# A change to a kernel

A Trainium2 kernel in raw Bass. Each change is traced through the code before it is run; then its result is given, and at the end why.

## The inputs

From the reference program:

~~~python
D_MODEL = 1024
BATCH = 1
SEQ = 256
DEPTH = 1
MEM_LEN = 256
HEAD_DIM = 64
N_HEADS = D_MODEL // HEAD_DIM
N_KV_GROUPS = 4
HEADS_PER_GROUP = N_HEADS // N_KV_GROUPS
CMP_BLOCK = 32
CMP_STRIDE = 16
SEL_BLOCK = 64
SEL_TOP_N = 16
WINDOW = 512
Q_BLOCK = 128
SEL_Q_CHUNK = 16
CONV_CH = D_MODEL
CONV_WIDTH = 31
X_HEADS = 4
X_HEAD_DIM = D_MODEL // X_HEADS
D_FF = int(math.ceil(8 * D_MODEL / 3 / 256)) * 256
REL_BUCKETS = 32
REL_MAX_DIST = 128
EPS = 1e-6
SPLIT_SIZES = (
    2 * CONV_CH,
    N_HEADS * HEAD_DIM,
    N_KV_GROUPS * HEAD_DIM,
    N_KV_GROUPS * HEAD_DIM,
    N_KV_GROUPS * HEAD_DIM,
    N_KV_GROUPS * HEAD_DIM,
    N_KV_GROUPS * HEAD_DIM,
    N_KV_GROUPS * HEAD_DIM,
    3 * N_HEADS,
    D_MODEL,
    D_MODEL,
)
N_IN = sum(SPLIT_SIZES)
SPLIT_POINTS = tuple(int(v) for v in np.cumsum(SPLIT_SIZES)[:-1])
D_MIX = D_MODEL
D_A = D_MIX // 2
D_B = D_MIX - D_A
A_GROUPS = 8
A_GROUP_DIM = D_A // A_GROUPS
CHUNK = 128
B_HEADS = 8
N_KEYS = 128
def setup_inputs(seed=0):
    out = dict(first_inputs(seed))
    for name, value in second_inputs(seed + 1).items():
        if name != "x":
            out[name + "_2"] = value
    return out
def setup_inputs(seed=0):
    import zlib
    import numpy as np
    out = dict(_drawn_inputs(seed))
    spreads = {}
    factors = {'norm_mix_g': 3.104,
     'conv_ln_g': 2.726,
     'norm_x_g': 6.649,
     'ln_v_g_2': 10.55,
     'ln_v_b_2': 9.861,
     'b_spatial_2': 10.412,
     'out_norm_a_g_2': 10.774,
     'out_norm_b_g_2': 10.305,
     'norm2_g_2': 9.936,
     'final_norm_g_2': 8.178,
     'conv_dw_b': 3.234,
     'conv_ln_b': 4.726,
     'norm_ffn_g': 4.305}
    for name, (base, spread) in spreads.items():
        noise = np.random.default_rng([zlib.crc32(name.encode()), seed]).standard_normal(out[name].shape)
        drawn = base * np.exp(spread * noise) if base else spread * noise
        out[name] = __import__('jax').numpy.asarray(drawn.astype(out[name].dtype))
    for name, factor in factors.items():
        out[name] = (out[name] * factor).astype(out[name].dtype)
    return out
~~~

## The kernel

This version passes the check below. Parts that the changes do not touch are left out, as marked.

~~~python
from contextlib import ExitStack
import math
import numpy as np
import concourse.bass as bass
from concourse import mybir
F32 = mybir.dt.float32
F32R = mybir.dt.float32r
BF16 = mybir.dt.bfloat16
U32 = mybir.dt.uint32
ALU = mybir.AluOpType
ACT = mybir.ActivationFunctionType
AX = mybir.AxisListType.X
P = 128
S = 256
TT = S // P
D = 1024
KC = D // P
# ... lines 18 to 21 left out
G, R, HD = 4, 4, 64
NH = G * R
# ... lines 24 to 34 left out
STAGES = [("xk", 8), ("uconv", 16), ("kc", 2), ("vc", 2), ("q", 8), ("ks", 2), ("kw", 2), ("gates", 1), ("v", 4),
          ("gattn", 8), ("gconv", 8), ("xv", 8), ("pwout", 16), ("xq", 8), ("xo", 8),
# ... lines 37 to 44 left out
def build(nc, stream, xT_d, memT_d, cols_d, dw_d, onehot_d, relb_d, pos_d, w1_d, w2_d, ident_d, iota_d,
          lnv_d, rope_d, wsT_d, bs_d, lc_d, skT_d, fg_d, out_d):
    ctx = ExitStack()
    with ctx:
# ... lines 49 to 52 left out
        raw = sb("ring_raw", [P, RING, D])
        w_hi = sb("ring_hi", [P, RING, D], F32R)
        w_lo = sb("ring_lo", [P, RING, D], F32R)
# ... lines 56 to 71 left out
        def at(offset, *dims):
            n = int(np.prod(dims))
            v = arena[:, offset:offset + n]
            if len(dims) == 2:
                v = v.rearrange("p (a b) -> p a b", a=dims[0])
            elif len(dims) == 3:
                v = v.rearrange("p (a b c) -> p a b c", a=dims[0], b=dims[1])
            elif len(dims) == 4:
                v = v.rearrange("p (a b c d) -> p a b c d", a=dims[0], b=dims[1], c=dims[2])
            return v
        xT = at(0, KC, S)
        hf = at(2048, KC, S)
# ... lines 84 to 89 left out
        gatt = at(15360, KC, S)
        bias = at(17408, NH, 384)
        mem2 = at(17408, KC, S)
        w1 = at(13312, 2, CMP_BLOCK // 2, HD)
        z = [at(15360, G + 1, S), at(29936, G + 1, S)]
        kx = at(23552, KC, S)
        vx = at(25600, TT, D)
        vconv = at(27648, KC, CONV_W - 1 + S)
        prob = at(29936, 2, 800)
        dw = at(31536, KC, CONV_W)
        w2 = at(31784, 2, P)
        cmid = at(32040, 2, G * NCMP)
        posterm = at(32160, 2)
        kcmp = at(32164, 2 * NCMP)
        gates = at(32194, 3, NH, TT)
        gates_by_row = act2[0:3 * NH, 0, :]
        vcmp = at(32290, 2, P)
        mean2 = at(32546, KC, 2)
# ... lines 108 to 114 stand in the diff
        pT = at(4096, 2, 2, 512)
        xprob = at(29936, 2, 512)
        xpT = at(4096, 2, 512)
        ua, va = at(6144, TT, 512), at(7168, TT, 512)
        q2, k2, v2 = (at(8192 + 1024 * n, TT, 512) for n in range(3))
        wsT = at(11264, 8, P)
        lnv = at(12288, 2, 512)
        rope = at(13312, TT, 2, 32)
        bs = at(13440, 8)
        stat = at(13448, 32)
        qk2T = at(13824, 2, 4, S)
        lc = at(15872, TT, S)
        mix = at(16384, 2, TT, 512)
        tmpA = at(18432, TT, 512)
        tmpB = at(19456, TT, 512)
        prob2 = at(20480, 2, 512)
        pT2 = at(21504, 8, 512)
        rinv8 = at(13480, 8, 2)
# ... lines 133 to 155 left out
        fin = at(0, TT, D)
        fsq = at(2048, TT, D)
        fg = hot[:].rearrange("p q t i -> p (q t i)")
        bank = [ctx.enter_context(nc.psum_tensor(f"bank{b}", [P, 512], F32)) for b in range(8)]
        bias_d = nc.dram_tensor("bias_rows", [NH, 512], F32, kind="Internal")
        landed = [sem(f"unit_landed{s}") for s in range(RING)]
        hi_ready = sem("hi_ready")
        first_half_hi, first_half_lo = sem("first_half_hi"), sem("first_half_lo")
        lo_ready, pool_lo = sem("lo_ready"), sem("pool_lo")
        unit_done = sem("unit_done")
# ... lines 166 to 235 left out
        wout2_bank = sem("wout2_bank")
        ffn_bank = sem("ffn_bank")
        sk_s = sem("sk_s")
        routed = sem("routed")
        route_t = sem("route_t")
        c_exp = sem("c_exp")
        c_sub = sem("c_sub")
        steps_built = sem("steps_built")
        tile_act = sem("tile_act")
        hot_built = sem("hot_built")
        hot_ready = sem("hot_ready")
        wall_ps = sem("wall_ps")
        ehid_hi = sem("ehid_hi")
        ehid_ready = sem("ehid_ready")
        fin_bank, fin_sq = sem("fin_bank"), sem("fin_sq")
        fin_out = sem("fin_out")
        fg_in = sem("fg_in")
# ... lines 253 to 260 stand in the diff
        READY = [KC * (k + 1 - sum(f < k for f in FROM_PSUM)) for k in range(12)]
        (N_MIX, N_X, N_FFN, N_2, N_PEER) = range(5)
        SQUARED = [1 + KC * (k - 1) for k in range(6)]
        RELEASED = {O_MIX: 0, O_XV: KC - 1, O_EXP: 2 * (KC - 1)}
        uses, filled, base = [0] * 8, {}, {}
        def pwout_unit(kind, n):
            return U["pwout"] + PWOUT.index((kind, n))
        def emptied(eng, name):
            b, n = filled[name]
            eng.wait_ge(bank_free[b], n)
        block = ctx.enter_context(nc.Block())
        @block.sync
        def _(sp):
            def load(u, slot, guarded):
                if guarded:
                    sp.wait_ge(lo_ready, u - RING + 1)
                src = stream[u] if isinstance(u, int) else stream[bass.ds(u, 1)].rearrange("a p n -> p (a n)")
                sp.dma_start(raw[:, slot, :], src).then_inc(landed[slot], 16)
            for half in range(2):
                c = slice(half * KC // 2, (half + 1) * KC // 2)
                sp.dma_start(hf[:, c, :], memT_d[:, c, :]).then_inc(mem_in[half], 16)
# ... lines 282 to 292 left out
                sp.dma_start(out_d[t * P:(t + 1) * P, :], fin[:, t, :]).then_inc(stored, 16)
            sp.wait_ge(stored, 16 * TT)
        @block.tensor
        def _(pe):
            def take(b, name=None):
                if uses[b]:
                    pe.wait_ge(bank_free[b], uses[b])
                uses[b] += 1
                if name is not None:
                    filled[name] = (b, uses[b])
            def drained(*banks):
                for b in banks:
                    pe.wait_ge(bank_free[b], uses[b])
            def unit(u):
                pe.wait_ge(lo_ready, u + 1)
            def three(out, wh, wl, xh, xl, start, stop, **kw):
                pe.matmul(out, wh, xh, start=start, stop=False, **kw)
                pe.matmul(out, wh, xl, start=False, stop=False, **kw)
# ... lines 311 to 322 stand in the diff
                    unit(u)
                else:
                    pe.wait_ge(first_half_lo, 1)
                take(b, name)
                for c in range(KC):
                    c0 = slice(c * P, (c + 1) * P)
                    if u == 0 and c == KC // 2:
                        unit(u)
                    if first is not None:
                        chunk_ready(first, c)
                    m = three(bank[b][:, 0:S], w_hi[:, s, c0], w_lo[:, s, c0], a_hi[:, c, :], a_lo[:, c, :],
                              c == 0, c == KC - 1)
                    if last and c < KC - 1:
                        m.then_inc(opnd_used, 1)
                m.then_inc(unit_done, 1)
            def chunk_of(u, b, c):
                c0 = slice(c * P, (c + 1) * P)
                m = three(bank[b][:, 0:S], w_hi[:, u % RING, c0], w_lo[:, u % RING, c0], a_hi[:, c, :], a_lo[:, c, :],
                          c == 0, c == KC - 1)
                if c == KC - 1:
                    m.then_inc(unit_done, 1)
            def project_two(u, banks, first):
                unit(u)
                unit(u + 1)
# ... lines 347 to 357 left out
            def row_unit(u0, j, b, first=None):
                s = (u0 + j) % RING
                unit(u0 + j)
                for k in range(2):
# ... lines 362 to 365 left out
                    for t in range(TT):
                        t0 = slice(t * P, (t + 1) * P)
                        o = bank[b + t][:, :]
                        pe.matmul(o, a_hi[:, c, t0], w_hi[:, s, n0], start=c == 0, stop=False)
                        pe.matmul(o, a_hi[:, c, t0], w_lo[:, s, n0], start=False, stop=False)
                        m = pe.matmul(o, a_lo[:, c, t0], w_hi[:, s, n0], start=False, stop=c == KC - 1)
                m.then_inc(unit_done, 1)
# ... lines 373 to 397 left out
            for n in range(8):
                project_cols(U["xk"] + n, 4 + cj % 4, ("xk", n), O_MEM if n == 0 else None, last=n == 7)
                cj += 1
                if n == 2:
                    pe.wait_ge(onehot_in, 32)
                    take(2, "brow")
                    pe.matmul(bank[2][0:NH, :], relb[0:32], onehot[0:32], start=True, stop=True).then_inc(brow_done, 1)
# ... lines 405 to 407 left out
            for n in range(2):
                take(4 + (cj + n) % 4, ("uconv", n))
            project_two(U["uconv"], (4 + cj % 4, 4 + (cj + 1) % 4), O_MIX)
            cj += 2
            for name in ("uconv", "kc", "vc", "q", "ks", "kw"):
                for n in range(2 if name == "uconv" else 0, dict(STAGES)[name]):
                    project_cols(U[name] + n, 4 + cj % 4, (name, n))
# ... lines 415 to 426 left out
            project_cols(U["gates"], 4, ("gates", "rows"))
# ... lines 428 to 480 left out
                            pe.matmul(o[r, kt * P:S], vrows[:, kt, v0], pT[:, hh % 2, b, n], start=b == 0 and kt == 0, stop=False,
                                      skip_group_check=True)
                for hh in both:
                    c, r, g, gp = head(hh)
                    pe.matmul(o[r, 0:S], vcmp[0:NCMP, gp, r], pT[0:NCMP, hh % 2, :, 384:512], start=False, stop=True,
                              skip_group_check=True).then_inc(attended, 1)
            for t in range(TT):
                take(6 + t, ("v", t))
            row_unit(U["v"], 0, 6)
            nsa_scores(0)
            row_unit(U["v"], 1, 6)
            emptied(pe, ("gates", "rows"))
            take(5, ("gates", "turned"))
            for t in range(TT):
                m = pe.transpose(bank[5][:, t * S:t * S + 3 * NH], gates_by_row[:, t * P:(t + 1) * P], ident[0:3 * NH, 0:3 * NH])
            m.then_inc(branch_gates, 1)
            for j in range(2, 4):
# ... lines 498 to 507 stand in the diff
                    unit(u)
                    take(7, ("gate", n))
                for c in range(half * KC // 2, (half + 1) * KC // 2):
                    c0 = slice(c * P, (c + 1) * P)
                    m = three(bank[7][:, 0:S], w_hi[:, s, c0], w_lo[:, s, c0], a_hi[:, c, :], a_lo[:, c, :], c == 0, c == KC - 1)
                    if n == 2 * KC - 1 and c < KC - 1:
                        m.then_inc(opnd_used, 1)
                if half:
                    m.then_inc(unit_done, 1)
            gate_slot(0)
            for pair in range(NH // 2):
                nsa_transposes(2 * pair)
                if pair + 1 < NH // 2:
                    nsa_scores(pair + 1)
                gate_half(2 * pair + 1, 0)
                nsa_transposes(2 * pair + 1)
                gate_half(2 * pair + 1, 1)
                nsa_values(pair)
                if pair + 1 < NH // 2:
# ... lines 527 to 536 left out
            for c in range(KC):
                pe.wait_ge(conv_sq, c + 1)
                m = pe.matmul(bank[1][:, 0:S], ones[:], hf[:, c, :], start=c == 0, stop=c == KC - 1)
# ... lines 540 to 544 left out
            def rows_out(u, n, xh, xl, name, landed_bank):
                unit(u)
# ... lines 547 to 549 left out
                for c in range(KC):
                    c0 = slice(c * P, (c + 1) * P)
                    m = three(bank[c // 2][:, (c % 2) * S:(c % 2 + 1) * S], w_hi[:, u % RING, c0], w_lo[:, u % RING, c0],
# ... lines 553 to 555 left out
                m.then_inc(unit_done, 1)
            for kind, n in PWOUT:
                u = pwout_unit(kind, n)
                if kind == 0:
                    project_cols(u, 4 + (n + 2) % 4, ("pw", n), O_CONV if n == 0 else None)
# ... lines 561 to 563 left out
            def x_query(n):
                project_cols(U["xq"] + n, (4, 5, 0, 1, 4, 5, 4, 5)[n], ("xq", n))
# ... lines 566 to 626 left out
            def ffn_up(u, slot, b, free):
# ... lines 628 to 630 left out
                for c in range(KC):
                    c0 = slice(c * P, (c + 1) * P)
                    m = three(bank[b][:, 0:S], w_hi[:, slot, c0], w_lo[:, slot, c0], a_hi[:, c, :], a_lo[:, c, :],
                              c == 0, c == KC - 1)
                m.then_inc(unit_done, 1)
            def ffn_down(u, slot, f, par, first=False, last=False):
                pe.wait_ge(lo_ready, u + 1)
                pe.wait_ge(hid_ready, f + 1)
                for c in range(KC):
                    c0 = slice(c * P, (c + 1) * P)
                    m = three(bank[c // 2][:, (c % 2) * S:(c % 2 + 1) * S], w_hi[:, slot, c0], w_lo[:, slot, c0],
# ... lines 642 to 644 left out
                m.then_inc(unit_done, 1)
# ... lines 646 to 783 left out
            for n in range(2 * PH):
                if n >= 2:
                    project_cols(U["wq2"] + n, 4 + n % 2, ("wq2", n), last=n == 2 * PH - 1)
# ... lines 787 to 804 left out
            def expert_up(u, slot, b, free, first=None):
                pe.wait_ge(lo_ready, u + 1)
                pe.wait_ge(bank_free[b], free)
                for c in range(KC):
# ... lines 809 to 811 left out
                    m = three(bank[b][:, 0:S], w_hi[:, slot, c0], w_lo[:, slot, c0], a_hi[:, c, :], a_lo[:, c, :],
                              c == 0, c == KC - 1)
                m.then_inc(unit_done, 1)
# ... lines 815 to 851 left out
            def expert_down(u, slot, n, par, last=False):
                pe.wait_ge(lo_ready, u + 1)
                pe.wait_ge(ehid_ready, n + 1)
                for t in range(TT):
                    t0 = slice(t * P, (t + 1) * P)
                    for half in range(2):
                        n0 = slice(half * 512, (half + 1) * 512)
                        o = bank[2 * t + half][:, :]
                        pe.matmul(o, h_hi[:, par, t0], w_hi[:, slot, n0], start=False, stop=False, skip_group_check=True)
                        pe.matmul(o, h_hi[:, par, t0], w_lo[:, slot, n0], start=False, stop=False, skip_group_check=True)
                        m = pe.matmul(o, h_lo[:, par, t0], w_hi[:, slot, n0], start=False, stop=last, skip_group_check=True)
                    if last and t == 0:
                        m.then_inc(fin_bank, 1)
                m.then_inc(unit_done, 1)
# ... lines 866 to 872 left out
        def _(pool):
# ... lines 874 to 880 left out
            pool.memset(ones[:], 1.0 / D).then_inc(init, 1)
# ... lines 882 to 887 left out
            pool.dma_start(bias_d.ap(), brow[0:NH]).then_inc(brow_out, 16)
# ... lines 889 to 892 left out
            def shared_lo(u):
                s, c = u % RING, slice(SHARE, D)
                pool.wait_ge(hi_ready, u + 1)
                pool.tensor_tensor(w_lo[:, s, c], raw[:, s, c], w_hi[:, s, c].bitcast(F32), ALU.subtract).then_inc(pool_lo, 1)
# ... lines 897 to 900 left out
            pool.dma_start(w2[HD:P, 1, 0:HD], w2_d[1]).then_inc(w1_in, 16)
            for kv in range(2):
                pool.dma_start(z[kv][0:HD, G, 0:CMP_BLOCK], pos_d[kv]).then_inc(w1_in, 16)
                pool.dma_start(z[kv][HD:P, G, 0:CMP_BLOCK - 1], pos_d[kv][:, 1:CMP_BLOCK]).then_inc(w1_in, 16)
            for u in SHARED[:4]:
                shared_lo(u)
            for kv, (name, src) in enumerate((("kc", kcT), ("vc", vcT))):
                for j in range(2):
                    emptied(pool, (name, j))
                for odd in range(2):
                    r = slice(odd * HD, (odd + 1) * HD)
                    pool.dma_start(z[kv][0:HD, odd:G:2, :], src[r, :, :]).then_inc(z_in[kv], 16)
                    pool.dma_start(z[kv][HD:P, odd:G:2, 0:S - 1], src[r, :, 1:S]).then_inc(z_in[kv], 16)
            bias_rows(1)
            for kv in range(2):
                pool.wait_ge(unit_done, U["uconv"] + 14 + 3 * kv)
                pool.dma_start(w1[:, kv, :, :].rearrange("p a b -> p (a b)"), w1_d[kv]).then_inc(w1_in, 16)
            for u in SHARED[4:7]:
# ... lines 919 to 925 stand in the diff
                        for t in range(TT):
                            n0, n1 = [(0, P), (P, 384)][t] if b < 2 else (t * NCMP, (t + 1) * NCMP)
# ... lines 928 to 933 stand in the diff
                if s and hh // 2 + 2 < NH // 2:
                    bias_rows(hh // 2 + 2)
                for pair, after_head in enumerate((1, 3, 9)):
                    if hh == after_head:
                        pool.wait_ge(taps, 2 * (CONV_W - 1) * (pair + 1))
                        if pair == 0:
                            pool.tensor_tensor(csum, cacc[:, 0, :], cacc[:, 1, :], ALU.add).then_inc(csum_seq, 1)
                        else:
                            pool.wait_ge(csum_seq, 2 * pair - 1)
                            pool.tensor_tensor(csum, csum, cacc[:, 2 * pair, :], ALU.add).then_inc(csum_seq, 1)
                            pool.wait_ge(csum_seq, 2 * pair)
                            pool.tensor_tensor(csum, csum, cacc[:, 2 * pair + 1, :], ALU.add).then_inc(csum_seq, 1)
            for h in range(XH):
                pool.wait_ge(xs_rinv, h + 1)
                emptied(pool, ("xs", h))
                for t in range(TT):
                    v = xprob[:, h % 2, t * S:(t + 1) * S]
                    ins = pool.tensor_scalar(v, v, rinv[:, h % 2, t:t + 1], 1.0, ALU.mult, ALU.mult)
                ins.then_inc(xs_scaled, 1)
            pool.wait_ge(norm_sum, 3)
            for dst, src in ((wsT, wsT_d), (rope, rope_d), (bs, bs_d), (lc, lc_d), (skT, skT_d), (iota, iota_d)):
                pool.dma_start(dst, src).then_inc(const2_in, 16)
# ... lines 956 to 964 left out
            pool.wait_ge(col_sum, 2)
            pool.tensor_copy(steps, iota[:, 0:TOPK].unsqueeze(2).to_broadcast([P, TOPK, P])).then_inc(steps_built, 1)
            for t in range(TT):
                emptied(pool, ("route", t))
            for n in range(BLOCKS):
                q = n % 2
                if n >= 2:
                    pool.wait_ge(wall_ps, n - 1)
                for j in range(TB):
                    token = slice(n * TB + j, n * TB + j + 1)
                    ins = pool.tensor_scalar(hot[:, q, j, :], iota_k[:], routeT[:, 1, token], None, ALU.is_equal)
                ins.then_inc(hot_built, 1)
            pool.wait_ge(wall_ps, BLOCKS)
            pool.dma_start(fg, fg_d.to_broadcast([P, D])).then_inc(fg_in, 16)
        @block.scalar
        def _(act):
            rounded, seq = [0], [0]
            def hi(u, slot):
# ... lines 983 to 990 stand in the diff
                rounded[0] = max(rounded[0], n)
            def after(ins):
                ins.then_inc(act_seq, 1)
                seq[0] += 1
                act.wait_ge(act_seq, seq[0])
            def from_unit(u):
                hi_to(u + RING)
                act.wait_ge(unit_done, u + 1)
            def copy_cols(name, n, dst, scale=1.0, func=ACT.Copy):
                from_unit(U[name] + n)
                b, _ = filled[(name, n)]
                act.activation(dst, bank[b][:, 0:S], func, scale=scale).then_inc(bank_free[b], 1)
            def copy_rows(name, first, dst, scale=1.0, func=ACT.Copy):
                from_unit(first + 3)
                for t in range(TT):
                    b, _ = filled[(name, t)]
                    act.activation(dst[t], bank[b][:, :], func, scale=scale).then_inc(bank_free[b], 1)
            def norm(k, b=3):
# ... lines 1009 to 1019 left out
            def operand(k, source, ready):
                hi_to(FIRST_USE[k] + RING - 2)
                for c in range(KC):
                    if c < KC - 1:
                        act.wait_ge(opnd_used, RELEASED[k] + c + 1)
                    else:
                        act.wait_ge(unit_done, FIRST_USE[k])
                    ready(c)
                    act.activation(a_hi[:, c, :], source(c), ACT.Copy).then_inc(opnd_hi, 1)
                hi_to(FIRST_USE[k] + RING - 1)
            def normed_operand(k, n):
                operand(k, lambda c: hf[:, c, :], lambda c: act.wait_ge(norm_out, KC * n + c + 1))
# ... lines 1032 to 1034 left out
            for half in range(2):
                act.wait_ge(mem_in[half], 16)
                for c in range(half * KC // 2, (half + 1) * KC // 2):
                    act.activation(a_hi[:, c, :], hf[:, c, :], ACT.Copy).then_inc(opnd_hi, 1)
                if half == 0:
                    act.wait_ge(landed[0], 16)
                    act.activation(w_hi[:, 0, 0:D // 2], raw[:, 0, 0:D // 2], ACT.Copy).then_inc(first_half_hi, 1)
                    act.activation(w_hi[:, 0, D // 2:D], raw[:, 0, D // 2:D], ACT.Copy).then_inc(hi_ready, 1)
# ... lines 1043 to 1045 left out
            for j in range(8):
# ... lines 1047 to 1052 left out
                if j == 2:
                    act.wait_ge(brow_done, 1)
                    act.activation(brow[0:NH, S:2 * S], bank[2][0:NH, 0:S], ACT.Copy).then_inc(bank_free[2], 1)
# ... lines 1056 to 1063 left out
            for j in range(KC):
                from_unit(U["uconv"] + 2 * j + 1)
                if j >= 2:
                    emptied(act, ("uconv", 2 * (j - 2)))
                b, _ = filled[("uconv", 2 * j + 1)]
                act.activation(act2[:, j % 2, :], bank[b][:, 0:S], ACT.Sigmoid).then_inc(bank_free[b], 1)
                if j:
                    emptied(act, ("uconv", 2 * (j - 1)))
                    first_tap(j - 1)
            for name, dst in (("kc", kcT), ("vc", vcT)):
                for j in range(2):
                    if (name, j) == ("kc", 1):
                        emptied(act, ("uconv", 2 * (KC - 1)))
                        first_tap(KC - 1)
                    copy_cols(name, j, dst[:, j, :])
            for j in range(8):
                copy_cols("q", j, qT[:, j, :], scale=HD ** -0.5)
            for name, dst in (("ks", ksT), ("kw", kwT)):
                for j in range(2):
                    copy_cols(name, j, dst[:, j, :])
            hi_to(U["gates"] + RING)
            for kv in range(2):
                act.wait_ge(cmp_h, kv + 1)
                r = slice(kv * HD, (kv + 1) * HD)
                after(act.activation(posterm[r, kv:kv + 1], bank[kv][r, G * NCMP:G * NCMP + 1], ACT.Copy))
# ... lines 1089 to 1091 left out
            for odd in range(2):
                r = slice(odd * HD, (odd + 1) * HD)
                k4 = bank[2][r, 0:G * NCMP].rearrange("p (a o n) -> p a o n", a=2, o=2)[:, :, odd, :]
                ins = act.activation(kcmp[r, :].rearrange("p (a n) -> p a n", a=2), k4, ACT.Copy)
            ins.then_inc(bank_free[2], 1)
            act.wait_ge(cmp_o, 2)
            act.activation(vcmp[0:NCMP], bank[3][0:NCMP, 0:2 * P].rearrange("p (a b) -> p a b", a=2), ACT.Copy)\
# ... lines 1099 to 1111 left out
            act.activation(gates_by_row, bank[b][0:3 * NH, 0:S], ACT.Sigmoid).then_inc(bank_free[b], 1)
# ... lines 1113 to 1116 left out
            for t in range(TT):
                ins = act.activation(gates[:, :, :, t], bank[b][:, t * S:t * S + 3 * NH].rearrange("p (b h) -> p b h", b=3), ACT.Copy)
# ... lines 1119 to 1122 left out
            def gate_copy(n, b=7):
                act.wait_ge(unit_done, U["gattn"] + n + 1)
                dst = gatt[:, n, :] if n < KC else gcon[:, n - KC, :]
                act.activation(dst, bank[b][:, 0:S], ACT.Copy).then_inc(bank_free[b], 1)
            def probs_out(hh):
# ... lines 1128 to 1131 left out
                for b in range(2):
                    act.activation(pT[:, s, b, :], bank[4 + b][:, :], ACT.Copy).then_inc(bank_free[4 + b], 1)
            def nsa_out(pair):
                act.wait_ge(attended, 2 * pair + 2)
                b, _ = filled[("o", pair)]
                act.activation(qT[:, pair, :], bank[b][:, 0:S], ACT.Copy).then_inc(bank_free[b], 1)
            for pair in range(NH // 2):
# ... lines 1139 to 1142 left out
                hi_to(U["gattn"] + 2 * pair + 1 + RING)
                if pair + 1 < NH // 2:
                    nsa_exp(2 * pair + 2, range(2))
                probs_out(2 * pair + 1)
                if pair + 1 == NH // 2:
                    operand(O_XV, lambda c: mem2[:, c, :], lambda c: act.wait_ge(mem2_in, 16))
                gate_copy(2 * pair + 1)
                if pair + 1 < NH // 2:
                    nsa_exp(2 * pair + 2, range(2, 6))
                    nsa_exp(2 * pair + 3)
                hi_to(U["gattn"] + 2 * pair + 2 + RING)
            nsa_out(NH // 2 - 1)
            hi_to(U["xv"] + RING)
            emptied(act, ("gate", 15))
# ... lines 1157 to 1159 left out
            for c in range(KC):
                act.wait_ge(conv_cent, c + 1)
                act.activation(hf[:, c, :], cacc[:, c, :], ACT.Square).then_inc(conv_sq, 1)
# ... lines 1163 to 1166 left out
            for c in range(KC):
                act.wait_ge(conv_ln, c + 1)
                act.activation(sq[:, c, :], hf[:, c, :], ACT.Silu, bias=cols[:, CONV_LNB, c:c + 1]).then_inc(conv_act, 1)
            copy_rows("xv0", U["xv"], [vx[:, t, 0:512] for t in range(TT)])
            for j in range(4):
                if j < 3:
                    hi_to(U["xv"] + 4 + j + RING)
                act.wait_ge(unit_done, U["xv"] + 4 + j + 1)
                for c in (2 * j, 2 * j + 1):
                    act.wait_ge(conv_act, c + 1)
                    act.activation(a_hi[:, c, :], sq[:, c, :], ACT.Copy).then_inc(opnd_hi, 1)
            copy_rows("xv1", U["xv"] + 4, [vx[:, t, 512:1024] for t in range(TT)])
            for i, (kind, n) in enumerate(PWOUT):
                hi_to(U["pwout"] + i + RING)
                if kind == 1 and n + 2 < KC or i == 1 or i == 2:
                    k = n + 2 if kind == 1 else i - 1
                    act.wait_ge(y_ready, k + 1)
                    if k >= 2:
                        act.wait_ge(unit_done, pwout_unit(1, k - 2) + 1)
                    act.activation(h_hi[:, k % 2, :], hf[:, k, :], ACT.Copy).then_inc(opnd_hi, 1)
            def tail_operand(name, k, gain, released):
                act.wait_ge(unit_done, FIRST_USE[k] - 1)
                for c in range(KC):
                    emptied(act, (name, c // 2))
                    if c == released:
                        act.wait_ge(unit_done, FIRST_USE[k])
                    act.activation(a_hi[:, c, :], xT[:, c, :], ACT.Copy, scale=cols[:, gain, c:c + 1]).then_inc(opnd_hi, 1)
# ... lines 1194 to 1205 left out
            def x_copy(h):
# ... lines 1207 to 1209 left out
                act.activation(xpT[:, h % 2, :], bank[7][:, :], ACT.Copy).then_inc(bank_free[7], 1)
            def x_hi(h):
                for k in range(2):
                    c = 2 * h + k
                    act.wait_ge(xo_done, c + 1)
                    dst = h_hi if h == 0 else a_hi
                    act.activation(dst[:, c, :], bank[(4 if h else 2) + k][:, 0:S], ACT.Copy).then_inc(opnd_hi, 1)
# ... lines 1217 to 1247 left out
            def ffn_hi(par, f):
                act.wait_ge(ffn_prod, f + 1)
                act.activation(h_hi[:, par, :], act2[:, par, :], ACT.Copy).then_inc(hid_hi, 1)
# ... lines 1251 to 1278 left out
            act.activation(std[0:2, :], bank[b][0:2, 0:S], ACT.Copy).then_inc(bank_free[b], 1)
# ... lines 1280 to 1286 left out
            act.activation(std[:], bank[7][:, 0:S], ACT.Sqrt, bias=eps[:, 0:1], scale=float(D)).then_inc(bank_free[7], 1)
            act.wait_ge(col_std, 4)
            def copy_scaled(name, dst, col, func=ACT.Copy):
                from_unit(U[name] + 3)
                for t in range(TT):
                    b, _ = filled[(name, t)]
                    act.activation(dst[:, t, :], bank[b][:, :], func, scale=col[:, t:t + 1]).then_inc(bank_free[b], 1)
# ... lines 1294 to 1299 left out
            def rotated_copies(n):
                for half in range(2):
                    act.wait_ge(qk_t, 2 * n + half + 1)
                    act.activation(qk2T[:, n, 2 * half:2 * half + 2, :].rearrange("p a b -> p (a b)"), bank[6 + half][:, :],
                                   ACT.Copy).then_inc(bank_free[6 + half], 1)
# ... lines 1305 to 1314 left out
            def probs_copy(h):
                b = 6 + h % 2
                act.wait_ge(p2t, h + 1)
                act.activation(pT2[:, h, :], bank[b][:, :], ACT.Copy).then_inc(bank_free[b], 1)
            def mix_hi(half):
                for c in range(4):
                    k = 4 * half + c
                    act.wait_ge(mix_t, 2 * half + c // 2 + 1)
                    act.activation(a_hi[:, k, :], bank[6 + c // 2][:, (c % 2) * S:(c % 2 + 1) * S], ACT.Copy,
# ... lines 1324 to 1345 left out
            def subkey_copy(hp):
                act.wait_ge(sk_s, hp + 1)
                b, _ = filled[("sk", hp)]
                act.activation(sc[:, :, hp, :], bank[b][:, 0:S].rearrange("p (t k) -> p t k", t=TT), ACT.Copy)\
                   .then_inc(bank_free[b], 1)
            for j in range(2 * PH):
# ... lines 1352 to 1356 left out
                if j == 9:
                    act.wait_ge(col_sum, 2)
                    act.activation(rcol, bank[7][:, 0:S:P], ACT.Copy).then_inc(bank_free[7], 1)
# ... lines 1360 to 1363 left out
            def early_gelu(i, k):
                u = u0 + k
                act.wait_ge(unit_done, i * RING + (u + 1))
                tile = wall[:, bass.ds(i * RING + k, 1), :].rearrange("p a t -> p (a t)")
                act.activation(tile, bank[4 + k % 2][:, 0:S], ACT.Gelu_apprx_tanh).then_inc(bank_free[4 + k % 2], 1)
                if not (isinstance(i, int) and k == RING - 1):
# ... lines 1370 to 1380 left out
            for t in range(TT):
                act.wait_ge(route_t, t + 1)
                act.activation(routeT[:, :, t * P:(t + 1) * P], bank[6 + t][:, 0:384].rearrange("p (a b) -> p a b", a=3), ACT.Copy)\
# ... lines 1384 to 1389 left out
            def hidden_hi(n, par):
                act.activation(h_hi[:, par, :], wall[:, bass.ds(n, 1), :].rearrange("p a t -> p (a t)"), ACT.Copy)\
                   .then_inc(ehid_hi, 1)
            for n in range(BLOCKS):
# ... lines 1394 to 1400 left out
                act.wait_ge(unit_done, u0 + n + 1)
# ... lines 1402 to 1405 left out
            def down(i, k):
                n = i * RING + k
                act.wait_ge(unit_done, n + u0)
# ... lines 1409 to 1421 left out
            for n in range(NEXP - RING, NEXP - 1):
                act.wait_ge(unit_done, u0 + n)
# ... lines 1424 to 1426 left out
                    hi(hi_end, hi_end % RING)
            after(act.activation(rinv[:, 1, 0:1], eps[:, 0:1], ACT.Sqrt))
            def fin_squares(t):
                for half in range(2):
                    ins = act.activation(fsq[:, t, half * 512:(half + 1) * 512], bank[2 * t + half][:, :], ACT.Square,
                                         accum_out=sums[:, t, half:half + 1])
                ins.then_inc(fin_sq, 1)
            def fin_std(t):
                act.wait_ge(stat_ready, TT + 3 + t)
                act.activation(rinv[:, 0, t:t + 1], rinv[:, 0, t:t + 1], ACT.Sqrt, bias=eps[:, 0:1], scale=1.0 / D).then_inc(stat_std, 1)
            act.wait_ge(fin_bank, 1)
            fin_squares(0)
            fin_std(0)
            act.wait_ge(unit_done, UNITS)
            fin_squares(1)
            fin_std(1)
        @block.vector
        def _(dve):
# ... lines 1445 to 1455 stand in the diff
                    lo(u, u % RING)
                split_done[0] = max(split_done[0], n)
            def after(ins):
                ins.then_inc(dve_seq, 1)
                seq[0] += 1
                dve.wait_ge(dve_seq, seq[0])
            def from_unit(u):
                lo_to(u + RING)
                dve.wait_ge(unit_done, u + 1)
            def rstd(b_name):
                emptied(dve, b_name)
                after(dve.reciprocal(std[:], std[:]))
            def normed(n, gain, dst):
                rstd(("norm", n))
                gained(gain, dst)
            def gained(gain, dst):
                for c in range(KC):
                    dve.scalar_tensor_tensor(dst[:, c, :], xT[:, c, :], cols[:, gain, c:c + 1], std[:], ALU.mult, ALU.mult)\
                       .then_inc(norm_out, 1)
            def operand_rest(k, source, chunks=range(KC)):
                if k != O_MIX:
                    lo_to(FIRST_USE[k] + RING - 2)
                for c in chunks:
                    dve.wait_ge(opnd_hi, KC * k + c + 1)
                    dve.tensor_tensor(a_lo[:, c, :], source(c), a_hi[:, c, :].bitcast(F32), ALU.subtract)\
# ... lines 1481 to 1490 left out
            for half in range(2):
                for c in range(half * KC // 2, (half + 1) * KC // 2):
                    dve.wait_ge(opnd_hi, c + 1)
                    dve.tensor_tensor(a_lo[:, c, :], hf[:, c, :], a_hi[:, c, :].bitcast(F32), ALU.subtract).then_inc(opnd_ready, 1)
                if half == 0:
                    dve.wait_ge(first_half_hi, 1)
                    dve.tensor_tensor(w_lo[:, 0, 0:D // 2], raw[:, 0, 0:D // 2], w_hi[:, 0, 0:D // 2].bitcast(F32), ALU.subtract)\
                       .then_inc(first_half_lo, 1)
                    dve.wait_ge(hi_ready, 1)
                    dve.tensor_tensor(w_lo[:, 0, D // 2:D], raw[:, 0, D // 2:D], w_hi[:, 0, D // 2:D].bitcast(F32), ALU.subtract)\
# ... lines 1501 to 1505 left out
            dve.memset(brow[0:NH, 0:S], NEG).then_inc(brow_sb, 1)
            dve.wait_ge(consts_in, 48)
            dve.tensor_tensor(cols[:, G_BOTH, :], cols[:, G_FINAL, :], cols[:, G_NORM1, :], ALU.mult)
            dve.memset(mean2[:, :, 0], 1.0 / D)
            dve.scalar_tensor_tensor(mean2[:, :, 1], cols[:, G_FINAL, :], 1.0 / D, cols[:, G_FINAL, :], ALU.mult, ALU.mult)
            lo_to(U["xk"] + 4 + RING)
            rstd(("norm", N_MIX))
            lo_to(U["uconv"] + 1)
            gained(G_MIX, hf)
            lo_to(U["uconv"] + 2)
            operand_rest(O_MIX, lambda c: hf[:, c, :])
            dve.wait_ge(init, 3)
            dve.wait_ge(brow_out, 16)
            def glu(j):
                dve.wait_ge(unit_done, U["uconv"] + 2 * j + 2)
                emptied(dve, ("uconv", 2 * j + 1))
                b, _ = filled[("uconv", 2 * j)]
                dve.tensor_tensor(vconv[:, j, CONV_W - 1:], bank[b][:, 0:S], act2[:, j % 2, :], ALU.mult)\
                   .then_inc(bank_free[b], 1)
                emptied(dve, ("uconv", 2 * j))
# ... lines 1526 to 1539 left out
            for u in range(U["uconv"], U["gates"]):
                lo_to(u + RING)
                j = u - U["uconv"] - 2
                if 0 <= j < 2 * KC and j % 2 == 0:
                    glu(j // 2)
                if u >= U["uconv"] + 6:
                    some_taps(6 if u + RING - 1 in SHARED else 4)
# ... lines 1547 to 1577 left out
            def nsa_weigh(hh):
                s = hh % 2
                dve.wait_ge(scale_ready, hh + 1)
                for b in range(3):
                    for t in range(TT):
                        n0, n1 = [(0, P), (P, 384)][t] if b < 2 else (t * NCMP, (t + 1) * NCMP)
                        v = prob[:, s, 384 * b + n0:384 * b + n1]
                        ins = dve.tensor_scalar(v, v, rinv[:, s, 2 * b + t:2 * b + t + 1], 1.0, ALU.mult, ALU.mult)
                ins.then_inc(scaled[s], 1)
# ... lines 1587 to 1590 left out
            some_taps(4)
            nsa_bias(0)
            nsa_bias(1)
            lo_to(U["v"] + 1 + RING)
            emptied(dve, ("gates", "turned"))
            nsa_scale(0)
            nsa_weigh(0)
            some_taps(2)
            nsa_scale(1)
            for j in range(2, 4):
                some_taps(3)
                lo_to(U["v"] + j + RING)
            for pair in range(NH // 2):
                if pair + 1 < NH // 2:
                    nsa_bias(2 * pair + 2)
                    some_taps(2)
                    nsa_bias(2 * pair + 3)
                lo_to(U["gattn"] + 2 * pair + 1 + RING)
# ... lines 1609 to 1616 stand in the diff
                    if 2 * pair + 3 == NH - 1:
                        nsa_weigh(NH - 1)
                    lo_to(U["gattn"] + 2 * pair + 2 + RING)
                some_taps(4)
            some_taps(KC * (CONV_W - 1))
            operand_rest(O_XV, lambda c: mem2[:, c, :], range(4))
            dve.wait_ge(csum_seq, 5)
            dve.wait_ge(taps, KC * (CONV_W - 1))
            after(dve.tensor_tensor(csum, csum, cacc[:, KC - 2, :], ALU.add))
            dve.tensor_tensor(csum, csum, cacc[:, KC - 1, :], ALU.add).then_inc(csum_done, 1)
            operand_rest(O_XV, lambda c: mem2[:, c, :], range(4, KC))
            lo_to(U["xv"] + RING)
            dve.wait_ge(conv_sum, 1)
            dve.wait_ge(taps, KC * (CONV_W - 1))
            for c in range(KC):
                dve.tensor_tensor(cacc[:, c, :], cacc[:, c, :], bank[0][:, 0:S], ALU.subtract).then_inc(conv_cent, 1)
            lo_to(U["xv"] + 1 + RING)
            dve.wait_ge(conv_var, 1)
            rstd("cvar")
            lo_to(U["xv"] + 2 + RING)
            for c in range(KC):
                dve.scalar_tensor_tensor(hf[:, c, :], cacc[:, c, :], cols[:, CONV_LNG, c:c + 1], std[:], ALU.mult, ALU.mult)\
# ... lines 1639 to 1643 left out
            for j in range(4):
                if j < 3:
                    lo_to(U["xv"] + 4 + j + RING)
                for c in (2 * j, 2 * j + 1):
                    dve.wait_ge(opnd_hi, KC * O_CONV + c + 1)
                    dve.tensor_tensor(a_lo[:, c, :], sq[:, c, :], a_hi[:, c, :].bitcast(F32), ALU.subtract).then_inc(opnd_ready, 1)
            def mixed_chunk(j):
                lo_to(pwout_unit(0, j) + RING)
                dve.wait_ge(unit_done, pwout_unit(0, j) + 1)
# ... lines 1653 to 1656 left out
                dve.tensor_tensor(hf[:, j, :], cacc[:, j, :], qT[:, j, :], ALU.add).then_inc(y_ready, 1)
            def mixed_rest(j):
                dve.wait_ge(opnd_hi, KC * O_Y + j + 1)
                dve.tensor_tensor(h_lo[:, j % 2, :], hf[:, j, :], h_hi[:, j % 2, :].bitcast(F32), ALU.subtract).then_inc(y_split, 1)
# ... lines 1661 to 1670 left out
            def add_bank(name, b, landed_bank, units):
                if b < 3:
                    dve.wait_ge(landed_bank, b + 1)
                else:
                    dve.wait_ge(unit_done, units)
                v = xT[:, 2 * b:2 * b + 2, :].rearrange("p a b -> p (a b)")
                dve.tensor_tensor(v, v, bank[b][:, :], ALU.add).then_inc(bank_free[b], 1)
            def rest_bank(name, b, k, gain):
                emptied(dve, (name, b))
                for c in (2 * b, 2 * b + 1):
                    dve.wait_ge(opnd_hi, KC * k + c + 1)
                    dve.scalar_tensor_tensor(a_lo[:, c, :], xT[:, c, :], cols[:, gain, c:c + 1], a_hi[:, c, :].bitcast(F32),
                                             ALU.mult, ALU.subtract).then_inc(opnd_ready, 1)
# ... lines 1684 to 1712 left out
            def x_lo(h):
                for k in range(2):
# ... lines 1715 to 1717 left out
                    dve.tensor_tensor(xl[:, c, :], bank[(4 if h else 2) + k][:, 0:S], xh[:, c, :].bitcast(F32), ALU.subtract)\
# ... lines 1719 to 1749 left out
            def ffn_pre(u, par):
                dve.wait_ge(unit_done, u + 1)
                dve.tensor_tensor(act2[:, par, :], bank[4 + 2 * par][:, 0:S], std[:], ALU.mult)\
                   .then_inc(bank_free[4 + 2 * par], 1)
            def ffn_gate(u, par, f, n):
                dve.wait_ge(unit_done, u + 2)
                dve.tensor_tensor(gate[:, par, :], bank[5 + 2 * par][:, 0:S], std[:], ALU.mult)\
# ... lines 1757 to 1759 left out
                dve.tensor_tensor(act2[:, par, :], gate[:, par, :], act2[:, par, :], ALU.mult).then_inc(ffn_prod, 1)
            def hidden_rest(par, hi_sem, ready, n):
                dve.wait_ge(hi_sem, n)
                dve.tensor_tensor(h_lo[:, par, :], act2[:, par, :], h_hi[:, par, :].bitcast(F32), ALU.subtract)\
# ... lines 1764 to 1812 left out
            for t in range(TT):
                if t:
                    lo_to(U["q2"] + 3 + RING)
                after(dve.tensor_scalar(va[:, t, :], va[:, t, :], stat[:, 2 * t:2 * t + 1], stat[:, 2 * t + 1:2 * t + 2],
                                        ALU.subtract, ALU.mult))
# ... lines 1818 to 1820 left out
            def rotate(name, rows, t):
# ... lines 1822 to 1826 left out
                for k, dst in enumerate((tmpA, tmpB)):
                    ins = dve.tensor_tensor(dst[:, t, :].rearrange("p (a b) -> p a b", b=32), x3,
                                            rope[:, t, k, :].unsqueeze(1).to_broadcast([P, 16, 32]), ALU.mult)
                after(ins)
                after(dve.tensor_tensor(xh[:, :, 0, :], ca[:, :, 0, :], sa[:, :, 1, :], ALU.subtract))
# ... lines 1832 to 1887 left out
            def mix_lo(half):
                for c in range(4):
                    k = 4 * half + c
                    dve.wait_ge(opnd_hi, KC * O_MIX2 + (k // 2 + 1) * 2)
                    dve.scalar_tensor_tensor(a_lo[:, k, :], bank[6 + c // 2][:, (c % 2) * S:(c % 2 + 1) * S], cols[:, G_OUT2, k:k + 1],
                                             a_hi[:, k, :].bitcast(F32), ALU.mult, ALU.subtract).then_inc(mix_split, 1)
# ... lines 1894 to 1926 left out
            for n in range(2 * PH * TT):
                hp, t = n // TT, n % TT
                if n == 4:
                    normed(N_PEER, G_NORM2, hf)
                if n == 2 * PH:
                    operand_rest(O_EXP, lambda c: hf[:, c, :])
# ... lines 1933 to 1950 left out
            dve.tensor_tensor(pick[:, 2, :, :].rearrange("p t (h k) -> p (t h) k", k=TOPK), cval,
                              cval[:, :, 0:1].to_broadcast([P, TT * PH, TOPK]), ALU.subtract).then_inc(c_sub, 1)
# ... lines 1953 to 2014 left out
            def hidden_lo(n, par):
                dve.wait_ge(ehid_hi, n + 1)
                dve.tensor_tensor(h_lo[:, par, :], wall[:, bass.ds(n, 1), :].rearrange("p a t -> p (a t)"),
                                  h_hi[:, par, :].bitcast(F32), ALU.subtract).then_inc(ehid_ready, 1)
# ... lines 2019 to 2054 left out
def c_units(w):
    k, n = w.shape
    return w.reshape(KC, P, n // P, P).transpose(2, 1, 0, 3).reshape(n // P, P, D)
def r_units(w):
    return w.reshape(4, 2, P, 512).transpose(0, 2, 1, 3).reshape(4, P, D)
# ... lines 2060 to 2066 left out
def kernel(**inputs):
# ... lines 2068 to 2073 left out
    cut = np.cumsum([2 * D, NH * HD] + [G * HD] * 6 + [3 * NH, D, D])
    wu, wq, wkc, wvc, wks, wvs, wkw, wvw, wg, wgc, wga = np.split(w, cut[:-1], axis=1)
    glu = np.stack([wu[:, :D].reshape(D, KC, P), wu[:, D:].reshape(D, KC, P)], axis=2).reshape(D, 2 * D)
    wg = wg.reshape(D, 3, NH)[:, [1, 2, 0]][:, :, heads].reshape(D, 3 * NH)
    gates = np.concatenate([wg, np.zeros((D, P - 3 * NH), np.float32)], axis=1)
    xkv, fin, fout = a["xkv_w"][0], a["ffn_in_w"][0], a["ffn_out_w"][0]
    F = FC * P
    fa, fb, fd = c_units(fin[:, :F]), c_units(fin[:, F:]), fout.reshape(FC, P, D)
# ... lines 2082 to 2085 left out
    pw, wout = c_units(a["conv_pw_w"][0][:, feats]), a["w_out"][0][feats].reshape(KC, P, D)
    w2i = a["w_in_2"][0]
    eu = a["expert_u_2"][0].reshape(NEXP, P, KC, P).transpose(0, 3, 2, 1).reshape(NEXP, P, D)
    ev = a["expert_v_2"][0].reshape(NEXP, P, D)
    stream = np.concatenate([
        c_units(xkv[:, :D]), c_units(glu), c_units(wkc), c_units(wvc),
        c_units(wq[:, feats]), c_units(wks), c_units(wkw), c_units(gates),
        r_units(np.concatenate([wvs, wvw], axis=1)), c_units(wga[:, feats]), c_units(wgc[:, feats]),
        r_units(xkv[:, D:D + 512]), r_units(xkv[:, D + 512:]),
        np.stack([(pw, wout)[kind][n] for kind, n in PWOUT]), c_units(a["xq_w"][0]), a["xo_w"][0].reshape(KC, P, D),
        np.stack(ffn)] + [r_units(w2i[:, 512 * n:512 * (n + 1)]) for n in (1, 2, 3, 0, 4)] + [
        a["w_out_2"][0].reshape(KC, P, D), c_units(a["w_query_2"][0]), eu, ev])
# ... lines 2098 to 2124 left out
    out = nc.dram_tensor("out_rows", (S, D), F32, kind="ExternalOutput").ap()
    build(nc, *args, out)
    r = run_bass_kernel_spmd(nc, [arrays], core_ids=[0])
    return r.results[0]["out_rows"].reshape(1, S, D)
~~~

## The check

Each version is built for the chip and then run in the instruction-level simulator with its race detector on. The run must end, and the outputs must be finite and agree with the reference within bounds. A version can fail by a data race, a semaphore race, a deadlock, NaN or inf, wrong values, a read of memory that it has not written, or a refusal by the build. The simulator fills memory that was never written with NaN and refuses most reads of bytes that still belong to an earlier tile.

## Change 1, to the kernel above

~~~diff
--- before.py
+++ after.py
@@ -108,7 +108,6 @@
         cols = at(32568, 11, KC)
         gate = at(6144, 2, S)
         csum = at(25600, S)
-        whole = [at(10240, D), at(26624, D)]
         onehot = at(6144, 512)
         relb = at(6656, NH)
         brow = at(6688, 512)
@@ -253,8 +252,7 @@
         stored = sem("stored")
         U = FIRST
         (O_MEM, O_MIX, O_XV, O_CONV, O_Y, O_X, O_XO, O_FFN, O_2, O_MIX2, O_PEER, O_EXP) = range(12)
-        WHOLE = [U["gattn"] + n for n in range(2, 16, 2)]
-        SHARED = [U["uconv"] + 6, U["uconv"] + 9, U["uconv"] + 12, U["uconv"] + 15, U["q"] + 3, U["q"] + 6, U["ks"] + 1]
+        SHARED = [U["uconv"] + 6, U["uconv"] + 9, U["uconv"] + 12, U["uconv"] + 15, U["q"] + 3, U["q"] + 6, U["ks"] + 1] + [U["gattn"] + n for n in range(2, 16, 2)]
         SHARE = 256
         FIRST_USE = [U[n] for n in ("xk", "uconv", "xv", "pwout", "pwout", "xq", "xo", "ffn", "va", "wout2", "wq2", "expert_u")]
         FROM_PSUM = (O_Y, O_XO, O_MIX2)
@@ -311,12 +309,6 @@
                 return pe.matmul(out, wl, xh, start=False, stop=stop, **kw)
             def chunk_ready(k, c):
                 pe.wait_ge(opnd_ready, READY[k] - KC + c + 1)
-            def project_whole(u, b, name):
-                unit(u)
-                take(b, name)
-                for c in range(KC):
-                    m = pe.matmul(bank[b][:, 0:S], whole[u // 2 % 2][:, c * P:(c + 1) * P], hf[:, c, :], start=c == 0, stop=c == KC - 1)
-                m.then_inc(unit_done, 1)
             def project_cols(u, b, name=None, first=None, last=False):
                 s = u % RING
                 if u:
@@ -498,10 +490,7 @@
                 row_unit(U["v"], j, 6)
             drained(4, 5)
             def gate_slot(n):
-                if U["gattn"] + n in WHOLE:
-                    project_whole(U["gattn"] + n, 7, ("gate", n))
-                else:
-                    project_cols(U["gattn"] + n, 7 if n else 0, ("gate", n))
+                project_cols(U["gattn"] + n, 7 if n else 0, ("gate", n))
             def gate_half(n, half):
                 u, s = U["gattn"] + n, (U["gattn"] + n) % RING
                 if half == 0:
@@ -919,7 +908,7 @@
                 shared_lo(u)
             for hh in range(NH):
                 s = hh % 2
-                if 0 < hh < NH - 2:
+                if s and hh < NH - 1:
                     pool.wait_ge(scale_ready, hh + 1)
                     pool.wait_ge(exped, hh + 1)
                     for b in range(3):
@@ -928,6 +917,8 @@
                             v = prob[:, s, 384 * b + n0:384 * b + n1]
                             ins = pool.tensor_scalar(v, v, rinv[:, s, 2 * b + t:2 * b + t + 1], 1.0, ALU.mult, ALU.mult)
                     ins.then_inc(scaled[s], 1)
+                if s and hh < NH - 1:
+                    shared_lo(SHARED[7 + hh // 2])
                 if hh == NH - 2:
                     pool.wait_ge(biased, NH)
                     pool.dma_start(mem2, memT_d).then_inc(mem2_in, 16)
@@ -983,8 +974,7 @@
                 act.wait_ge(landed[slot], (u - slot) * (16 // RING) + 16)
                 if not isinstance(u, int) or u >= RING:
                     act.wait_ge(unit_done, u - RING + 1)
-                dst = whole[u // 2 % 2] if isinstance(u, int) and u in WHOLE else w_hi[:, slot, :]
-                act.activation(dst, raw[:, slot, :], ACT.Copy).then_inc(hi_ready, 1)
+                act.activation(w_hi[:, slot, :], raw[:, slot, :], ACT.Copy).then_inc(hi_ready, 1)
             def hi_to(n):
                 for u in range(rounded[0], min(n, UNITS)):
                     hi(u, u % RING)
@@ -1445,11 +1435,11 @@
             split_done, seq = [0], [0]
             def lo(u, slot):
                 dve.wait_ge(hi_ready, u + 1)
-                n = 1 if isinstance(u, int) and u in WHOLE else D
+                n = D
                 if isinstance(u, int) and u in SHARED:
                     dve.wait_ge(pool_lo, SHARED.index(u) + 1)
                     n = SHARE
-                dve.tensor_tensor(w_lo[:, slot, 0:n], raw[:, slot, 0:n], (raw if n == 1 else w_hi)[:, slot, 0:n].bitcast(F32), ALU.subtract)\
+                dve.tensor_tensor(w_lo[:, slot, 0:n], raw[:, slot, 0:n], w_hi[:, slot, 0:n].bitcast(F32), ALU.subtract)\
                    .then_inc(lo_ready, 1)
             def lo_to(n):
                 for u in range(split_done[0], min(n, UNITS)):
@@ -1609,8 +1599,7 @@
                 some_taps(3)
                 if pair + 1 < NH // 2:
                     nsa_scale(2 * pair + 2)
-                    if 2 * pair + 2 == NH - 2:
-                        nsa_weigh(NH - 2)
+                    nsa_weigh(2 * pair + 2)
                 some_taps(3)
                 if pair + 1 < NH // 2:
                     nsa_scale(2 * pair + 3)
~~~

### Trace

1. The diff, in order.
 - `whole` (arena 10240 and 26624) is removed.
 - `WHOLE` is removed. `SHARED` grows from 7 to 14 units, adding gattn+2, +4, ... +14.
 - `project_whole` is removed. `gate_slot` always calls `project_cols`, on bank 7 or, for n = 0, bank 0.
 - Pool weighs only odd heads below 15 and then calls `shared_lo(SHARED[7 + hh // 2])`.
 - ACT's `hi` always writes `w_hi[:, slot, :]`.
 - DVE's `lo` always subtracts `w_hi` over D columns, or over 256 for a shared unit.
 - DVE now weighs every even head `2 * pair + 2`.

2. Unit numbers from the printed `STAGES`: xk 0-7, uconv 8-23, kc 24-25, vc 26-27, q 28-35, ks 36-37, kw 38-39, gates 40, v 41-44, gattn 45-52, gconv 53-60 (gattn+8 to gattn+15). The new shared units are 47, 49, 51, 53, 55, 57, 59, at `SHARED` indices 7 to 13.

3. `RING` is defined on a line left out, so it is bounded from printed lines. `(u - slot) * (16 // RING) + 16` must give 16 per lap of a slot, so `RING` divides 16. The arena reaches at least 32568 + 88 = 32656 words, which is 130,624 bytes, and the three ring tensors take 12,288 bytes per slot. Eight slots would give at least 228,928 bytes, above the roughly 208 KiB that the Trainium skill's SBUF page leaves usable. So `RING` is at most 4.

4. Is it 4 or 2? The old buffers `whole[u // 2 % 2]` were rewritten after `act.wait_ge(unit_done, u - RING + 1)`. With 4, the even gate units u and u-2 overlap and two buffers are needed; with 2, one would do. DVE's start calls `lo_to(U["xk"] + 4 + RING)`, then `lo_to(U["uconv"] + 1)`, then `lo_to(U["uconv"] + 2)`: with 4 that runs 8, 9, 10, one unit at a time. `bank[4 + k % 2]`, with k running inside a lap, also implies k above 1. The printed lines point to `RING` = 4.

5. Is every head weighed once? DVE: 0, then 2, 4, ... 14, then 15 from the unchanged `if 2 * pair + 3 == NH - 1`. Pool: 1, 3, ... 13. `scaled[0]` gets eight increments from DVE; `scaled[1]` gets seven from Pool and one from DVE. No head is missing or doubled.

6. Are the shared columns right? `shared_lo` writes `w_lo[:, s, 256:D]` after `hi_ready` reaches u+1, and DVE writes columns 0 to 255 after `pool_lo` reaches index+1. The ACT write of `w_hi` waited for `unit_done`, u-3, so unit u-4 has finished with the slot's `w_hi` and `w_lo`. The reload of `raw` waits for `lo_ready`, which follows both subtractions. The columns are disjoint and complete, and both subtractions are legal SBUF operations.

7. Is `project_cols` fed correctly for even gate units? It reads `a_hi` and `a_lo`, which the odd gate units already use from O_MIX; they are released by `opnd_used` only at n = 15. The bank, the `filled` entry and the single `unit_done` increment match the removed function. This closes.

8. Pool's added wait, first trip. At hh = 1 Pool waits `scale_ready` 2 and `exped` 2, weighs, then runs `shared_lo(SHARED[7])`, unit 47, taking `pool_lo` to 8. DVE has issued `nsa_scale(0)`, `nsa_weigh(0)`, `nsa_scale(1)` before `for j in range(2, 4)`. At j = 3, `lo_to(U["v"] + j + RING)` is `lo_to(48)`, whose last unit is 47. It waits `pool_lo` 8, which needs only work already issued on DVE. The first trip can proceed.

9. Pair 0 on DVE. The order is `nsa_bias(2)`, `some_taps(2)`, `nsa_bias(3)`, then `lo_to(U["gattn"] + 2 * pair + 1 + RING)` = `lo_to(50)`, covering units 48 and 49. Unit 48 is not shared. Unit 49 is gattn+4, in `SHARED` at index 8, so DVE executes `dve.wait_ge(pool_lo, SHARED.index(u) + 1)`, that is `pool_lo` at least 9.

10. Who takes `pool_lo` to 9? The call with 7 + hh // 2 = 8, at hh = 3; hh = 2 does no shared unit. Before it, hh = 3 executes `pool.wait_ge(scale_ready, hh + 1)`, that is 4. The first seven shared calls were all made before the loop, so no other increment can stand in.

11. Who takes `scale_ready` to 4? The body of `nsa_scale` is left out, but the printed `nsa_weigh` and Pool both wait hh + 1 for head hh, so four increments belong to heads 0 to 3. In pair 0, `nsa_scale(2 * pair + 2)` and `nsa_scale(2 * pair + 3)` stand after `lo_to(50)` on the same DVE queue. While DVE waits in `lo(49)`, heads 2 and 3 are not scaled and `scale_ready` stays at 2.

12. Could DVE pass that wait? The Trainium skill's TensorE page states that DVE is strict FIFO, so `nsa_scale(3)` cannot overtake the wait. The cycle is DVE `pool_lo` >= 9 -> Pool hh = 3 `scale_ready` >= 4 -> DVE `nsa_scale(3)`, behind the first wait. The old code did not have it: unit 49 was in `WHOLE`, and DVE's `lo` made a one-column subtraction with no Pool wait.

13. Would the other ring size escape? With 2, the same call would end at unit 47 in pair 0, needing hh = 1 only, and pair 1 at unit 49, needing hh = 3 after pair 0's scaling. That order works, so the verdict rests on step 4, where several independent lines agree on 4.

14. Other places. Removing the `whole` buffers drops only accesses, and the even-head weighing on DVE follows its own `nsa_scale` of the same head. No earlier failure appears: step 8's stage completes with finite data. The forecast is a hang in pair 0 on every schedule, with DVE waiting on `pool_lo` 9 and Pool on `scale_ready` 4. The residual doubt is the unprinted `RING`.

Verdict before the run: it deadlocks (chance of passing: 8 in 100).

### Result

The version deadlocked.

~~~text
DeadlockException: Deadlock detected!
simulate(): machine quiescent with 17 timeline(s) still parked — deadlock:
  core 0 I-12200: parked on SemWait { wait: SyncWait { sync_type: semaphore, id: 107, ant_name: Some("lo_ready"), wait_mode: sem_ge_reg, wait_value: None, wait_reg: Some("SP_tmp_75") }, receive_overhead_ns: 0 }
  core 0 I-1471: parked on SemWait { wait: SyncWait { sync_type: semaphore, id: 161, ant_name: Some("even_scaled"), wait_mode: sem_ge_imm, wait_value: Some(2), wait_reg: None }, receive_overhead_ns: 12 }
  core 0 I-6077: parked on SemWait { wait: SyncWait { sync_type: semaphore, id: 160, ant_name: Some("scale_ready"), wait_mode: sem_ge_imm, wait_value: Some(4), wait_reg: None }, receive_overhead_ns: 8 }
  core 0 I-6872: parked on SemWait { wait: SyncWait { sync_type: semaphore, id: 163, ant_name: Some("probsT"), wait_mode: sem_ge_imm, wait_value: Some(3), wait_reg: None }, receive_overhead_ns: 4 }
  core 0 I-9280: parked on SemWait { wait: SyncWait { sync_type: semaphore, id: 108, ant_name: Some("pool_lo"), wait_mode: sem_ge_imm, wait_value: Some(9), wait_reg: None }, receive_overhead_ns: 7 }
[cut]
~~~

## Trying a fix

Steps 9 to 12 found this cycle. In the message, `pool_lo` 9 is DVE's wait in `lo(49)`, and `scale_ready` 4 is Pool's wait at hh = 3. `even_scaled` 2 is downstream: head 2 is weighed after `lo_to(50)`.

~~~diff
--- before.py
+++ after.py
@@ -919,5 +919,6 @@
                     ins.then_inc(scaled[s], 1)
                 if s and hh < NH - 1:
-                    shared_lo(SHARED[7 + hh // 2])
+                    for k in range(7 if hh == 1 else 8 + hh // 2, min(9 + hh // 2, len(SHARED))):
+                        shared_lo(SHARED[k])
                 if hh == NH - 2:
                     pool.wait_ge(biased, NH)
~~~

Pool now makes unit 49 + 2 * pair after weighing head 2 * pair + 1, before DVE must scale the next heads. Indices 7 to 13 each occur once. The hh = 9 call precedes the wait for 180 `taps`, which DVE likely passes only after pair 2's `lo_to`. The new risk is Pool waiting for `hi_ready`: ACT's left-out lines in each pair likely need only heads already weighed. Later bias rows and sums follow that wait and seem early enough. Chance of passing: 85 in 100.

The patched version passed the check.

The pass confirms that the wait cycle is gone, and the check found no second fault behind it; the patched version was not run on a chip. The patch cures the fault and keeps all seven new shared units. It gives up some slack: Pool's later `bias_rows` and `csum` work stands behind an earlier `hi_ready` wait. The forecast guessed at left-out ACT lines and at the 180 `taps`; the pass proves neither guess.

## Why change 1 failed

A wait may ask only for an increment that can be made without work queued behind that wait on the same engine. This rests on the code's waits and on the Trainium skill's TensorE page, which calls DVE strict FIFO. Before the change, DVE's `lo` had no Pool wait for a unit in `WHOLE`. A chip would hang as well (not run).

The trace in hindsight. The forecast of the trace was right, and steps 9 to 12 decided it.

Step 8 is false where it says `pool_lo` 8 "needs only work already issued on DVE". Pool also waits there for `exped` 2, and `shared_lo` waits for `hi_ready` 48, which ACT's `hi` supplies. The first trip did proceed: the parked wait is for the next value.

Steps 3 and 4 inferred `RING` from printed lines because its own line is left out; the parked waits fit 4, and step 13's case of 2 would have passed pair 0. Step 11 rested on the left-out body of `nsa_scale`, and the parked `scale_ready` wait supports it. The patched version passed after only the place of the `shared_lo` calls was changed, which agrees with the cycle that these steps found.

To carry over. When part of a weight split moves to another engine's loop, check for each trip that the unit the consumer waits for is produced without a value that the consumer issues only after that wait; here the ring's look-ahead made pair 0 need the second of the new shared units.
